# A change to a kernel

A Trainium2 kernel in raw Bass. Each change is traced through the code before it is run; then its result is given, and at the end why.

## The inputs

From the reference program:

~~~python
D_MODEL = 1024
BATCH = 1
SEQ = 512
DEPTH = 2
ATTN_HEAD_DIM = 64
ATTN_HEADS = D_MODEL // 128
ATTN_KV_HEADS = ATTN_HEADS // 4
ROPE_DIM = ATTN_HEAD_DIM // 4
ROPE_THETA = 500000.0
WINDOW = 128
ATTN_BLOCK = 128
MLSTM_HEAD_DIM = 128
MLSTM_HEADS = D_MODEL // 256
MLSTM_CHUNK = 64
CONV_WIDTH = 4
N_EXPERTS = 16
N_GROUPS = 4
EXPERTS_PER_GROUP = N_EXPERTS // N_GROUPS
TOP_K = 2
D_FF_EXPERT = D_MODEL // 2
MOE_BLOCK = 256
EPS = 1e-6
ATTN_Q_W = ATTN_HEADS * ATTN_HEAD_DIM
ATTN_KV_W = ATTN_KV_HEADS * ATTN_HEAD_DIM
MLSTM_W = MLSTM_HEADS * MLSTM_HEAD_DIM
IN_WIDTHS = (ATTN_Q_W, ATTN_KV_W, ATTN_KV_W, 2 * MLSTM_W, MLSTM_W, MLSTM_HEADS, MLSTM_HEADS, MLSTM_W, D_MODEL, D_MODEL)
D_IN = ATTN_Q_W + 2 * ATTN_KV_W + 4 * MLSTM_W + 2 * MLSTM_HEADS + 2 * D_MODEL
kernel_name = "hybrid_swa_mlstm_grouped_moe_trunk"
~~~

The reference program's inputs, by name, type and shape:

~~~text
x: float32 [1, 512, 1024]
c: float32 [1, 1024]
positions: int32 [1, 512]
ada_w: float32 [2, 1024, 6144]
ada_b: float32 [2, 6144]
norm_mix_w: float32 [2, 1024]
norm_ffn_w: float32 [2, 1024]
w_in: float32 [2, 1024, 4872]
b_igate: float32 [2, 4]
b_fgate: float32 [2, 4]
q_norm_w: float32 [2, 64]
k_norm_w: float32 [2, 64]
sinks: float32 [2, 8]
conv_w: float32 [2, 4, 1024]
conv_b: float32 [2, 1024]
mlstm_norm_w: float32 [2, 512]
w_attn_up: float32 [2, 512, 1024]
w_mlstm_up: float32 [2, 512, 1024]
w_out: float32 [2, 1024, 1024]
router_w: float32 [1024, 16]
router_bias: float32 [16]
w_gate: float32 [2, 16, 1024, 512]
w_up: float32 [2, 16, 1024, 512]
w_down: float32 [2, 16, 512, 1024]
~~~

## The kernel

This version passes the check below. Parts that the changes do not touch are left out, as marked.

~~~python
from contextlib import ExitStack
import numpy as np
import concourse.bass as bass
from concourse import mybir
ALU = mybir.AluOpType
ACT = mybir.ActivationFunctionType
F32 = mybir.dt.float32
BF16 = mybir.dt.bfloat16
I32 = mybir.dt.int32
U32 = mybir.dt.uint32
AX = mybir.AxisListType
P = 128
# ... lines 13 to 15 left out
MB = 64
RING = 6
BUF = 3
HEAD_ADA = 4
STREAM = [(0, c) for c in range(HEAD_ADA, 12)] + [(1, c) for c in range(HEAD_ADA)]
N_OWN = 8
ADA_AT = {("mqk", 3): 0, ("mqk", 5): 1, ("mqk", 7): 2, ("mv", 1): 3, ("mv", 3): 4, ("mo", 1): 5, ("mo", 3): 6,
          ("ya", 1): 7, ("yb", 1): 8, ("yb", 3): 9, ("yb", 5): 10, ("yb", 7): 11}
# ... lines 24 to 30 stand in the diff
    for m in range(8):
        o += [("mqk", m)]
# ... lines 33 to 55 left out
def trunk(nc, x, c, positions, ada_w, ada_b, norm_mix_w, norm_ffn_w, w_in, b_igate, b_fgate,
          q_norm_w, k_norm_w, sinks, conv_w, conv_b, mlstm_norm_w, w_attn_up, w_mlstm_up, w_out,
          router_w, router_bias, w_gate, w_up, w_down, out):
    _, S, D = x.shape
    DEPTH = ada_w.shape[0]
    NT = S // P
    KD = D // P
# ... lines 63 to 67 left out
    HM = b_igate.shape[1]
    DM = 128
    E = router_w.shape[1]
    NG = 4
    EG = E // NG
# ... lines 73 to 79 left out
    GI = group_order(NT, HM, HM)
# ... lines 81 to 83 left out
    with ExitStack() as ctx:
        def sb(name, shape, dt=F32):
            return ctx.enter_context(nc.sbuf_tensor(name, shape, dt))
        ring = sb("weight_ring", [P, RING, 4096])
        xs = sb("x_tokens", [P, NT, D])
        regA = sb("regA", [P, NT * D])
        hT = sb("h_features", [P, KD, S])
        regB = sb("regB", [P, 6 * S])
        regP = sb("regP", [P, 2 * 2 * 512])
# ... lines 93 to 95 left out
        xn = regA[:, :].rearrange("p (i d) -> p i d", i=NT)
# ... lines 97 to 110 left out
        prm = regP[:, 1024:1024 + P]
        crow = regP[0:KD, 1024 + P:1024 + 2 * P]
        rt = regP[:, 0:1024]
# ... lines 114 to 129 left out
        yb = mflat[:, 3072:3584]
        zeros = vaug[:, :, :, :].rearrange("p a b c -> p (a b c)")[:, 0:D]
        rows4 = mflat[0:HM, D:D + 6 * S].rearrange("p (r t) -> p r t", r=6)
        yg = [hT[:, :, :].rearrange("p a b -> p (a b)").rearrange("p (i d) -> p i d", i=NT), xn]
# ... lines 134 to 145 left out
        ident = sb("ident", [P, P])
# ... lines 147 to 161 left out
        pc = sb("param_cols", [P, P])
        modc = sb("mod_cols", [P, 48])
        modn = sb("next_mod_cols", [P, 16])
        A1 = sb("scale1", [P, KD])
# ... lines 166 to 168 left out
        g2bc = sb("g2_rows", [P, 512])
# ... lines 170 to 183 left out
        Mb = sb("assigned_bf16", [P, NT, E], BF16)
        slot_u = sb("slot_index", [P, 2, NT], U32)
        wsel = sb("gate_weights", [P, 2, NT])
        tabs = sb("block_tables", [1, 64], I32)
        ps = [ctx.enter_context(nc.psum_tensor(f"bank{b}", [P, 512], F32)) for b in range(8)]
# ... lines 189 to 219 stand in the diff
        xn_ready, qk_ready, qk_sq = lsem("xn_ready"), lsem("qk_ready"), lsem("qk_sq")
        s_ready, s_read, m_ready, e_ready, p_norm, pt_ready, pt_evac, o_ready, o_evac = (lsem(n) for n in (
            "s_ready", "s_read", "m_ready", "e_ready", "p_norm", "pt_ready", "pt_evac", "o_ready", "o_evac"))
        rows_ready = lsem("rows_ready")
        gates_f, stack_zero = lsem("gates_f"), lsem("stack_zero")
        ma_ready, ma_act, w_ready, mb_ready, ic_ready, c_upd, hm_ready = (lsem(n) for n in (
# ... lines 226 to 236 stand in the diff
            return ap[bass.ds(l, 1)]
# ... lines 238 to 245 left out
        def item(l, name):
            if name in COLS:
                c0, w = COLS[name]
                return slot(name, 8, w), cols8(w_in, l, c0, w)
            if name in ("wo0", "wo1"):
                r = 512 * int(name[2])
                return slot(name, 4, D), lay(w_out, l)[:, r:r + 512, :].rearrange("a (k p) n -> p (a k) n", p=P)
            return slot(name, 4, D), cols8({"ya": w_attn_up, "yb": w_mlstm_up}[name], l, 0, D)
        def of(w, l, e):
            return w.rearrange("l e (k p) f -> (l e) p k f", p=P)[bass.ds(l * E + e, 1)].rearrange("a p k f -> p (a k) f")
        def blocks_through(eng, e):
# ... lines 257 to 271 stand in the diff
        def wait_head(eng, sem, t, each, k):
            if isinstance(t, int):
# ... lines 274 to 288 stand in the diff
            def params(l):
                def rows(dst, src):
                    sp.dma_start(dst, src).then_inc(params_in, 16)
# ... lines 292 to 307 left out
            with nc.allow_non_contiguous_dma(reason="positions by token"):
                sp.dma_start(rt[:, 0:NT].bitcast(I32), positions.rearrange("a (i p) -> p (a i)", p=P)).then_inc(const_in, 16)
# ... lines 310 to 318 stand in the diff
            params(0)
            sp.dma_start(xs[:, :, :], x.rearrange("a (i p) d -> p (a i) d", p=P)).then_inc(x_in, 16)
# ... lines 321 to 334 stand in the diff
                    if n:
                        sp.wait_ge(mid_ready, n)
                    sp.dma_start(ada_w8[:, 1:KD, :], src[:, 1:KD, :]).then_inc(ada_in, 16)
# ... lines 338 to 348 stand in the diff
                load_ada(0)
                with sp.If(l == 0):
                    sp.wait_ge(zeroed, 3)
# ... lines 352 to 376 stand in the diff
                    sp.dma_start(up_w[p], of(w_up, l, e)).then_inc(w_gu[p], 16)
                def load_expert(p, e):
                    wait_reg(sp, gu_ready, blocks_through(sp, e - BUF))
                    load_gate(p, e)
                    load_up(p, e)
# ... lines 382 to 389 stand in the diff
                load_gate(1, 1)
                load_ada(11)
                sp.wait_ge(mid_ready, len(STREAM))
                sp.dma_start(xs[:, :, :], xsave.rearrange("(i p) d -> p i d", p=P)).then_inc(x_back, 16)
# ... lines 394 to 400 left out
                sp.wait_ge(pj_ready, GI[("rl", 0)] + 1)
# ... lines 402 to 407 stand in the diff
                for e in range(E // BUF * BUF, E):
# ... lines 409 to 423 stand in the diff
            po = nc.gpsimd
# ... lines 425 to 457 left out
            def power(n, dst, src):
                pool.wait_ge(pow_ask, n)
                w = src.shape[1]
                po.tensor_tensor(dst, src, nhalf[:, 0:w], ALU.pow).then_inc(pow_done, 1)
            def head_power(t):
                for i in range(NT):
# ... lines 464 to 471 stand in the diff
                for i in range(NT):
# ... lines 473 to 487 left out
                through(pool, "wo", 2 * NT - 1)
# ... lines 489 to 501 stand in the diff
                with pool.Fori(1, E // BUF) as i:
                    for p in range(BUF):
# ... lines 504 to 517 stand in the diff
            act.wait_ge(dve_const, 1)
            ac.activation(sinr[:, :, :].rearrange("p i f -> p (i f)"), rt[:, 64:96], ACT.Sin).then_inc(act_const, 1)
            ac.activation(cosr[:, :, :].rearrange("p i f -> p (i f)"), rt[:, 96:128], ACT.Sin).then_inc(act_const, 1)
            act.wait_ge(c_cols, 1)
# ... lines 522 to 531 left out
            def head_rows(t):
                for j in range(HEAD_ADA):
                    wait_head(act, head_sum, t, HEAD_ADA, j + 1)
                    if j >= 2:
                        wait_head(act, head_bc, t, HEAD_ADA, j - 1)
# ... lines 537 to 554 stand in the diff
                    ac.activation(small[:, 512:640], bank[:, 0:128], ACT.Square).then_inc(free, 1)
                bank, free = ready(act, "gates")
                act.wait_ge(head_bc, HEAD_ADA)
# ... lines 558 to 586 left out
                def att_exp(u):
                    n, g = u // HKV, u % HKV
                    lo = 0 if n else P
                    act.wait_ge(m_ready, u + 1)
                    a = att[:, u % 2, :]
                    for h in range(4):
                        ac.activation(prob[:, u % 2, h, lo:256], prob[:, u % 2, h, lo:256], ACT.Exp,
                                      bias=a[:, 4 + h:5 + h], accum_out=a[:, 8 + h:9 + h])
# ... lines 595 to 652 left out
                def m_act_b(u):
                    c_, h = u // HM, u % HM
                    act.wait_ge(mb_ready, u + 1)
                    if c_ > 0:
                        if u >= HM + 2:
                            act.wait_ge(c_upd, u - 1)
                        ac.activation(icb[:, u % 2, :], ps[4 + u % 2][:, 256:256 + DM + 1], ACT.Copy,
                                      scale=colR[:, c_, 1, h:h + 1]).then_inc(ic_ready, 1)
# ... lines 661 to 680 left out
                for k in range(1, KD, 2):
                    bank, free = ready(act, "h2T", k)
                    ac.activation(hT[:, k, :], bank[:, :], ACT.Identity, scale=A2[:, k:k + 1],
                                  bias=modc[:, 24 + k:25 + k]).then_inc(free, 1)
# ... lines 685 to 687 left out
                bank, free = ready(act, "lg")
# ... lines 689 to 694 stand in the diff
                        last = ac.activation(xT[:, k, :], ps[2][:, MB * k:MB * k + MB], ACT.Identity,
                                             scale=A2[:, k:k + 1], bias=modc[:, 24 + k:25 + k])
                    last.then_inc(xt_evac_a, 1)
# ... lines 698 to 733 left out
                wait_reg(act, xg_in[0], ((nb + 4) // 2) * 16)
# ... lines 735 to 741 stand in the diff
            pe.wait_ge(const_in, 16 * 4)
            pe.wait_ge(pool_const, 2)
            te.transpose(ps[2][:, 0:KD], crow, ident[0:KD, 0:KD]).then_inc(c_cols, 1)
            pe.wait_ge(act_const, 3)
            pe.wait_ge(dve_const, 3)
            def column_sums(bank, rows):
                for q in range(4):
                    ins = te.matmul(bank[:, q:q + 1], rows[:, P * q:P * q + P], ones[:, 0:1], start=True, stop=True)
# ... lines 750 to 756 stand in the diff
                        pe.wait_ge(head_in[j], 16)
# ... lines 758 to 763 left out
                        ins.then_inc(head_sum, 1)
# ... lines 765 to 775 stand in the diff
                        pe.wait_ge(pj_free[g % 2], g // 2)
                    return pj[g % 2]
                def mod_sum(n):
                    pe.wait_ge(mid_ready, n + 1)
                    bank = take("ada", n)
                    if STREAM[n][1] in (4, 5, 10, 11):
                        ins = te.matmul(bank[:, :], ones[:, :], sum_buf(n), start=True, stop=True)
# ... lines 783 to 799 stand in the diff
                        ins = te.matmul(bank[:, 0:w], hT[:, k, P * i:P * i + P], wv[:, k, :], start=(k == 0), stop=(k == KD - 1))
# ... lines 801 to 815 stand in the diff
                    g = k % 4
                    ins = te.matmul(bank[32 * g:32 * g + 32, :], wgz[:, k, :], hT[:, k, :], start=(k < 4), stop=(k >= 4))
                ins.then_inc(pj_ready, 1)
                def qk_transposes(i):
                    pe.wait_ge(qk_ready, i + 1)
                    for name, c0, n in (("qT", 0, 4), ("kT", 4, 2)):
# ... lines 822 to 824 left out
                        ins.then_inc(pj_ready, 1)
# ... lines 826 to 832 stand in the diff
                    if u >= 1:
# ... lines 834 to 950 left out
                pe.wait_ge(merged_ready, 8)
# ... lines 952 to 959 stand in the diff
                                            slot(f"wo{k // 4}", 4, D)[:, k % 4, 512 * h:512 * h + 512], start=(k == 0), stop=(k == KD - 1))
                        ins.then_inc(pj_ready, 1)
# ... lines 962 to 987 left out
                for j in range(NT):
                    ins = te.matmul(bank[:, E * NT:E * NT + E], onesb[:, :], Mb[:, j, :], start=(j == 0), stop=(j == NT - 1))
# ... lines 990 to 995 stand in the diff
                        ins = te.transpose(ps[(2, 6)[k % 2]][:, MB * k:MB * k + MB], xg[p][:, P * k:P * k + P],
                                           ident[MB * p:MB * p + MB, MB * p:MB * p + MB])
                    ins.then_inc(xt_ready, 1)
# ... lines 999 to 1051 left out
                pe.wait_ge(ht_evac, nb)
                pe.wait_ge(y_taken, nb)
                last = (E - 1) % BUF
                wait_reg(pe, w_dn[last], (l + 1) * (HELD[last] * DN[last]))
# ... lines 1056 to 1062 stand in the diff
            cstep = [0]
            def clink(ins):
# ... lines 1065 to 1103 left out
            def hlink(ins):
                hn[0] += 1
                ins.then_inc(head_step, 1)
                dve.wait_ge(head_step, hn[0])
            def head_norm(t, i):
                wait_head(dve, head_sq, t, NT, i + 1)
                hlink(ve.tensor_scalar(ss[:, i:i + 1], ss[:, i:i + 1], 1.0 / D, EPS, ALU.mult, ALU.add))
# ... lines 1111 to 1117 stand in the diff
                ve.sem_inc(mod_ready, 1)
# ... lines 1119 to 1130 stand in the diff
                    n[0] += 1
                    ins.then_inc(dve_step, 1)
                    dve.wait_ge(dve_step, n[0])
# ... lines 1134 to 1137 left out
                def mod_chunk(n):
# ... lines 1139 to 1142 left out
                    elif j in (4, 5):
                        h = j - 4
# ... lines 1145 to 1151 stand in the diff
                    ve.sem_inc(free, 1)
                    if j == 9:
                        link(ve.tensor_tensor(modc[:, 24:40], modc[:, 24:40], pc[:, 84:100], ALU.add))
                        link(ve.scalar_tensor_tensor(A2[:, :], modc[:, 32:40], 1.0, pc[:, 8:16], ALU.add, ALU.mult))
                def sum_ada(n):
# ... lines 1157 to 1160 left out
                        link(ve.scalar_tensor_tensor(acc, ada_w8[:, k, :], cz[:, k, 0:1], acc, ALU.mult, ALU.add))
                    ve.sem_inc(mid_ready, 1)
# ... lines 1163 to 1171 stand in the diff
                    dve.wait_ge(pj_free[g % 2], g // 2 + 1)
                    dve.wait_ge(pj_free[1 - g % 2], (g - 1) // 2 + 1)
# ... lines 1174 to 1210 left out
                def att_max(u):
                    nb_, g = u // HKV, u % HKV
                    lo = 0 if nb_ else P
# ... lines 1214 to 1311 left out
                def m_state(u):
# ... lines 1313 to 1320 left out
                    kv = ps[6 + u % 2][:, 0:DM + 1]
# ... lines 1322 to 1327 left out
                def m_finish(c_):
# ... lines 1329 to 1339 left out
                    mo = mo_t[:, c_, :].rearrange("p (h n) -> p h n", h=HM)
# ... lines 1341 to 1365 left out
                for j in range(8):
# ... lines 1367 to 1370 left out
                    ve.sem_inc(free, 1)
                    ve.sem_inc(tb_sum, 1)
                    if ("yb", j) in ADA_AT:
                        mod_chunk(ADA_AT["yb", j])
                    if j % 2 == 0:
                        sum_ada(N_OWN + j // 2)
                dve.wait_ge(x_back, 16)
                for i in range(NT):
                    for h in range(2):
                        bank, free = ready(dve, "wo", 2 * i + h)
                        link(ve.scalar_tensor_tensor(regP[:, 0:512], bank[:, :], 0.5, g1bc[:, 512 * h:512 * h + 512], ALU.mult, ALU.mult))
                        ve.sem_inc(free, 1)
                        link(ve.tensor_tensor(xs[:, i, 512 * h:512 * h + 512], xs[:, i, 512 * h:512 * h + 512], regP[:, 0:512], ALU.add))
                    ve.sem_inc(x_upd, 1)
# ... lines 1385 to 1394 left out
                s_, sel = r(0, 64), r(64, 64)
# ... lines 1396 to 1422 left out
                og, tmp, red, ing, o1, o2 = r(256, 16), r(272, 16), r(288, 4), r(292, 16), r(308, 16), r(324, 16)
                first_max(og, gs, tmp, red)
                big = r(340, 64)
                link(ve.tensor_tensor(big.rearrange("p (g j) -> p g j", j=EG), v4, og.unsqueeze(2).to_broadcast([P, NT * NG, EG]), ALU.mult))
                link(ve.tensor_reduce(ing.rearrange("p (i j) -> p i j", j=EG), big.rearrange("p (i g j) -> p i j g", g=NG, j=EG), AX.X, ALU.add))
# ... lines 1428 to 1448 stand in the diff
                link(ve.tensor_copy(cnt, bank[:, 0:80]))
                link(ve.tensor_tensor(cmp.rearrange("p (e k) -> p e k", k=7), cnt[:, 64:80].unsqueeze(2).to_broadcast([P, E, 7]),
                                      thr[:, :].unsqueeze(1).to_broadcast([P, E, 7]), ALU.is_gt))
                link(ve.tensor_reduce(nbk, cmp.rearrange("p (e k) -> p e k", k=7), AX.X, ALU.add))
# ... lines 1453 to 1466 stand in the diff
                link(ve.tensor_reduce(rt[0:1, 512:544], tb32.rearrange("p (b e) -> p b e", e=E), AX.X, ALU.add))
                ve.tensor_copy(tabs[0:1, 0:32], rt[0:1, 512:544])
# ... lines 1469 to 1474 stand in the diff
                    for k in range(1, KD, 2):
                        last = ve.tensor_scalar(xT[:, k, :], ps[6][:, MB * k:MB * k + MB], A2[:, k:k + 1], modc[:, 24 + k:25 + k], ALU.mult, ALU.add)
                    last.then_inc(xt_evac_d, 1)
# ... lines 1478 to 1483 stand in the diff
                ve.tensor_tensor(hx, ps[3][64:P, :], hsil[64:P, :], ALU.mult).then_inc(hx_ready, 1)
                dve.wait_ge(xt_ready, 2)
                xt_dve()
                with dve.Fori(0, nb1) as b:
# ... lines 1488 to 1492 left out
                    dve.wait_ge(y_ready, b + 1)
                    dve.wait_ge(y_out, b * 32 + 32)
                    y_row()
# ... lines 1496 to 1521 stand in the diff
        "q_norm_w", "k_norm_w", "sinks", "conv_w", "conv_b", "mlstm_norm_w", "w_attn_up", "w_mlstm_up",
        "w_out", "router_w", "router_bias", "w_gate", "w_up", "w_down"]
def kernel(**inputs):
# ... lines 1525 to 1528 left out
    for name in _INS:
        a = np.ascontiguousarray(inputs[name])
        arrays[f"in_{name}_dram"] = a
        args.append(nc.dram_tensor(f"in_{name}_dram", a.shape, mybir.dt.from_np(a.dtype), kind="ExternalInput").ap())
    args.append(nc.dram_tensor("out_0_dram", inputs["x"].shape, F32, kind="ExternalOutput").ap())
# ... lines 1534 to 1536 left out
~~~

## The check

Each version is built for the chip and then run in the instruction-level simulator with its race detector on. The run must end, and the outputs must be finite and agree with the reference within bounds. A version can fail by a data race, a semaphore race, a deadlock, NaN or inf, wrong values, a read of memory that it has not written, or a refusal by the build. The simulator fills memory that was never written with NaN and refuses most reads of bytes that still belong to an earlier tile.

## Change 1, to the kernel above

~~~diff
--- before.py
+++ after.py
@@ -24,7 +24,7 @@
 def group_order(NT, NH, HM):
     def sums(name, i):
         return [("ada", ADA_AT[name, i])] if (name, i) in ADA_AT else []
-    o = [("h1T", k) for k in range(8)]
+    o = []
     for i in range(NT):
         o += [("q", i), ("kv", i)]
     o += [("gates", 0)]
@@ -189,31 +189,36 @@
         pj = ps[0:2]
         att_s = [ps[2], ps[3]]
         att_t = [ps[4], ps[5]]
-        cleared = []
+        mix_sems, moe_sems = [], []
         def lsem(name):
             s = ctx.enter_context(nc.semaphore(name))
-            cleared.append(s)
+            mix_sems.append(s)
+            return s
+        def esem(name):
+            s = ctx.enter_context(nc.semaphore(name))
+            moe_sems.append(s)
             return s
         def gsem(name):
             return ctx.enter_context(nc.semaphore(name))
         const_in, pool_const, dve_const, act_const = (gsem(n) for n in (
             "const_in", "pool_const", "dve_const", "act_const"))
-        zeroed, rows_zeroed, c_cols, x_in, meet_a, meet_b = (gsem(n) for n in (
-            "zeroed", "rows_zeroed", "c_cols", "x_in", "meet_a", "meet_b"))
+        zeroed, rows_zeroed, c_cols, x_in = (gsem(n) for n in ("zeroed", "rows_zeroed", "c_cols", "x_in"))
+        mix_done, mix_cleared, moe_done, moe_cleared = (gsem(n) for n in ("mix_done", "mix_cleared", "moe_done", "moe_cleared"))
         params_in, scattered = gsem("params_in"), gsem("scattered")
         head_in = [gsem(f"head_in{n}") for n in range(HEAD_ADA)]
         head_sum, head_row, head_bc, head_read, param_cols, mod_ready = (gsem(n) for n in (
             "head_sum", "head_row", "head_bc", "head_read", "param_cols", "mod_ready"))
         head_sq, head_ask, head_pow, head_xn, head_step = (gsem(n) for n in (
             "head_sq", "head_ask", "head_pow", "head_xn", "head_step"))
-        yg_in = [gsem(f"yg_in{i}") for i in range(NT)]
+        yg_in = [[gsem(f"yg_in{k}_{i}") for i in range(NT)] for k in range(2)]
         w_dn = [gsem(f"w_down{p}") for p in range(BUF)]
         HELD = [len(range(p, E, BUF)) for p in range(BUF)]
-        early_in = {n: gsem(f"{n}_in") for n in ("q", "kv", "mqk0")}
-        item_in = {n: lsem(f"{n}_in") for n in ("mqk1", "mv", "mo", "ga0", "ga1", "ya", "yb", "gb0", "gb1", "wo0", "wo1")}
+        item_in = {n: lsem(f"{n}_in") for n in ("q", "kv", "mqk0", "mqk1", "mv", "mo", "ga0", "ga1", "ya", "yb",
+                                                "gb0", "gb1", "wo0", "wo1")}
         x_kept = gsem("x_kept_out")
         ada_in, x_back = lsem("ada_in"), lsem("x_back")
-        xg_in, y_out = [lsem("xg_in0"), lsem("xg_in1")], lsem("y_out")
+        xg_in, y_out = [esem("xg_in0"), esem("xg_in1")], esem("y_out")
+        g2_in, h1_ready, h1_free = lsem("g2_in"), lsem("h1_ready"), lsem("h1_free")
         pj_ready, mid_ready = lsem("pj_ready"), lsem("mid_ready")
         pj_free = [lsem("pj_free0"), lsem("pj_free1")]
         dve_step, pow_ask, pow_done = (lsem(n) for n in ("dve_step", "pow_ask", "pow_done"))
@@ -226,11 +231,11 @@
             "ma_ready", "ma_act", "w_ready", "mb_ready", "ic_ready", "c_upd", "hm_ready"))
         tb_sum, merged_ready, x_upd, ffn_sq = (lsem(n) for n in ("tb_sum", "merged_ready", "x_upd", "ffn_sq"))
         conv_in, conv_z, conv_t = lsem("conv_in"), lsem("conv_z"), lsem("conv_t")
-        routed, tables, combined = lsem("routed"), lsem("tables"), lsem("combined")
+        routed, tables, combined = lsem("routed"), lsem("tables"), esem("combined")
         xt_ready, xt_evac_a, xt_evac_d, gu_ready, sil_ready, hx_ready, ht_ready, ht_evac, y_ready, y_taken = (
-            lsem(n) for n in ("xt_ready", "xt_evac_a", "xt_evac_d", "gu_ready", "sil_ready", "hx_ready",
+            esem(n) for n in ("xt_ready", "xt_evac_a", "xt_evac_d", "gu_ready", "sil_ready", "hx_ready",
                               "ht_ready", "ht_evac", "y_ready", "y_taken"))
-        w_gu = [lsem(f"w_gate_up{p}") for p in range(BUF)]
+        w_gu = [esem(f"w_gate_up{p}") for p in range(BUF)]
         DN = (16, 32, 16)
         out_done, passed = gsem("out_done"), gsem("passed")
         def lay(ap, l):
@@ -257,15 +262,14 @@
             return eng.value_load(tabs[0:1, bass.ds(e + 32, 1)], min_val=1, max_val=MAXB)
         def through(eng, name, i):
             eng.wait_ge(pj_ready, GI[(name, i)] + 1)
-        def arrived(eng, l, name):
-            if name in early_in:
-                wait_reg(eng, early_in[name], l * 16 + 16)
-            else:
-                eng.wait_ge(item_in[name], 16)
+        def arrived(eng, name):
+            eng.wait_ge(item_in[name], 16)
         def ready(eng, name, i=0):
             g = GI[(name, i)]
             eng.wait_ge(pj_ready, g + 1)
             return pj[g % 2], pj_free[g % 2]
+        def h1_bank(i, half):
+            return ps[4 + 2 * (i % 2) + half]
         def wait_reg(eng, sem, value):
             eng.wait_ge(sem, value)
             eng.sem_inc(passed, 1)
@@ -274,15 +278,11 @@
                 eng.wait_ge(sem, t * each + k)
             else:
                 wait_reg(eng, sem, t * each + k)
-        def layer_end(eng, l, mine):
-            eng.sem_inc(meet_a, 1)
-            wait_reg(eng, meet_a, l * 5 + 5)
-            for s in mine:
-                eng.sem_clear(s)
-            eng.sem_inc(meet_b, 1)
-            wait_reg(eng, meet_b, l * 5 + 5)
-        def share(n):
-            return cleared[n::5]
+        def start_layer(eng, l):
+            wait_reg(eng, mix_cleared, l + 1)
+        def start_experts(eng, l):
+            eng.sem_inc(mix_done, 1)
+            wait_reg(eng, moe_cleared, l + 1)
         block = ctx.enter_context(nc.Block())
         @block.sync
         def _(sp):
@@ -310,9 +310,9 @@
             sp.dma_start(rbias[:, :], router_bias.rearrange("(a e) -> a e", a=1).to_broadcast([P, E])).then_inc(const_in, 16)
             def load_head(j):
                 sp.dma_start(head_w[j], cols8(ada_w, 0, 512 * j, 512)).then_inc(head_in[j], 16)
-            def load_early(l, name):
+            def load(l, name):
                 dst, src = item(l, name)
-                sp.dma_start(dst, src).then_inc(early_in[name], 16)
+                sp.dma_start(dst, src).then_inc(item_in[name], 16)
             load_head(0)
             sp.wait_ge(zeroed, 2)
             sp.dma_start(rwz[:, :, 0:E], router_w.rearrange("(k p) e -> p k e", p=P)).then_inc(const_in, 16)
@@ -321,14 +321,15 @@
             for j in range(1, HEAD_ADA):
                 load_head(j)
             for name in ("q", "kv", "mqk0"):
-                load_early(0, name)
+                load(0, name)
+            sp.wait_ge(head_sum, HEAD_ADA)
+            for name in ("mqk1", "mv", "mo"):
+                load(0, name)
+            sp.sem_inc(mix_cleared, 1)
             with sp.Fori(0, DEPTH) as l:
                 nxt = nc.s_assert_within(l + 1, 1, DEPTH - 1, skip_runtime_bounds_check_because="used where l < DEPTH - 1 only")
-                sp.dma_start(g2bc[0:64, :], lay(ada_b, l)[:, 5 * D:5 * D + 512].to_broadcast([64, 512])).then_inc(y_out, 16)
-                sp.dma_start(g2bc[64:P, :], lay(ada_b, l)[:, 5 * D + 512:6 * D].to_broadcast([64, 512])).then_inc(y_out, 16)
-                def load(name):
-                    dst, src = item(l, name)
-                    sp.dma_start(dst, src).then_inc(item_in[name], 16)
+                sp.dma_start(g2bc[0:64, :], lay(ada_b, l)[:, 5 * D:5 * D + 512].to_broadcast([64, 512])).then_inc(g2_in, 16)
+                sp.dma_start(g2bc[64:P, :], lay(ada_b, l)[:, 5 * D + 512:6 * D].to_broadcast([64, 512])).then_inc(g2_in, 16)
                 def load_ada(n):
                     ahead, c_ = STREAM[n]
                     src = cols8(ada_w, DEPTH - 1 if ahead else l, 512 * c_, 512)
@@ -338,11 +339,6 @@
                     if 1 <= n <= N_OWN:
                         through(sp, "ada", n - 1)
                     sp.dma_start(ada_w8[:, 0:1, :], src[:, 0:1, :]).then_inc(ada_in, 16)
-                with sp.If(l == 0):
-                    sp.wait_ge(head_sum, HEAD_ADA)
-                load("mqk1")
-                load("mv")
-                load("mo")
                 wait_reg(sp, head_xn, l * NT + NT)
                 sp.dma_start(xsave.rearrange("(i p) d -> p i d", p=P), xs[:, :, :]).then_inc(x_kept, 16)
                 wait_reg(sp, x_kept, l * 16 + 16)
@@ -352,25 +348,29 @@
                     sp.dma_start(xd.rearrange("(n p) d -> p n d", p=P),
                                  zeros.unsqueeze(1).to_broadcast([P, ROWS // P, D])).then_inc(rows_zeroed, 16)
                 through(sp, "q", NT - 1)
-                load("ga0")
+                load(l, "ga0")
+                wait_reg(sp, moe_done, l * 4 + 4)
+                for done in moe_sems:
+                    sp.sem_clear(done)
+                sp.sem_inc(moe_cleared, 1)
                 load_ada(1)
                 load_ada(2)
                 through(sp, "mqk", 7)
-                load("ga1")
+                load(l, "ga1")
                 load_ada(3)
                 load_ada(4)
                 through(sp, "mv", NT - 1)
-                load("ya")
+                load(l, "ya")
                 load_ada(5)
                 load_ada(6)
                 through(sp, "mo", NT - 1)
-                load("yb")
+                load(l, "yb")
                 load_ada(7)
                 load_ada(8)
                 through(sp, "ga", 3)
-                load("gb0")
+                load(l, "gb0")
                 through(sp, "ga", 7)
-                load("gb1")
+                load(l, "gb1")
                 def load_gate(p, e):
                     sp.dma_start(gate_w[p], of(w_gate, l, e)).then_inc(w_gu[p], 16)
                 def load_up(p, e):
@@ -382,8 +382,8 @@
                 through(sp, "ya", 7)
                 load_gate(0, 0)
                 through(sp, "hmT", NT - 1)
-                load("wo0")
-                load("wo1")
+                load(l, "wo0")
+                load(l, "wo1")
                 load_ada(9)
                 load_ada(10)
                 through(sp, "gb", 3)
@@ -402,6 +402,10 @@
                 load_gate(2, 2)
                 sp.wait_ge(xt_ready, 1)
                 load_up(2, 2)
+                wait_reg(sp, mix_done, l * 4 + 4)
+                for done in mix_sems:
+                    sp.sem_clear(done)
+                sp.sem_inc(mix_cleared, 1)
                 with sp.Fori(1, E // BUF) as i:
                     for p in range(BUF):
                         load_expert(p, i * BUF + p)
@@ -409,15 +413,19 @@
                     load_expert(e % BUF, e)
                 with sp.If(l < DEPTH - 1):
                     wait_reg(sp, gu_ready, blocks_through(sp, E - 3))
-                    load_early(nxt, "q")
-                    load_early(nxt, "kv")
+                    load(nxt, "q")
+                    load(nxt, "kv")
                     wait_reg(sp, y_ready, blocks_through(sp, E - 2))
-                    load_early(nxt, "mqk0")
+                    load(nxt, "mqk0")
+                    wait_reg(sp, gu_ready, blocks_through(sp, E - 1))
+                    load(nxt, "mqk1")
+                    load(nxt, "mv")
+                    wait_reg(sp, y_ready, blocks_through(sp, E - 1))
+                    load(nxt, "mo")
                 with sp.If(l == DEPTH - 1):
                     for i in range(NT):
                         sp.wait_ge(combined, i + 1)
                         sp.dma_start(out[0, P * i:P * i + P, :], xs[:, i, :]).then_inc(out_done, 16)
-                layer_end(sp, l, share(0))
             sp.wait_ge(out_done, 16 * NT)
         @block.gpsimd
         def _(pool):
@@ -464,8 +472,10 @@
                     wait_head(pool, head_ask, t, NT, i + 1)
                     po.tensor_tensor(rs[:, i:i + 1], ss[:, i:i + 1], nhalf[:, 0:1], ALU.pow).then_inc(head_pow, 1)
             head_power(0)
+            pool.sem_inc(moe_done, 1)
             with pool.Fori(0, DEPTH) as l:
-                pool.wait_ge(pj_ready, GI[("h1T", KD - 1)] + 1)
+                start_layer(pool, l)
+                pool.wait_ge(h1_ready, 2 * NT)
                 po.memset(rstack[:, :], 0.0).then_inc(stack_zero, 1)
                 for i in range(NT):
                     power(1 + i, rsq[:, 0:10], ssq[:, 0:10])
@@ -489,13 +499,14 @@
                 load_down(2, 2)
                 pool.wait_ge(xn_ready, NT)
                 pool.wait_ge(rows_zeroed, 16)
-                for k in range(2):
-                    pool.wait_ge(routed, 2 + k)
+                for k in (1, 0):
+                    pool.wait_ge(routed, 3 - k)
                     for i in range(NT):
                         po.indirect_dma_start(out=xd, out_offset=bass.IndirectOffsetOnAxis(ap=slot_u[:, k, i:i + 1], axis=0),
                                               in_=xn[:, i, :], in_offset=None).then_inc(scattered, 16)
                 pool.wait_ge(tables, 1)
                 nb = po.value_load(tabs[0:1, 47:48], min_val=E, max_val=MAXB)
+                start_experts(pool, l)
                 def next_down(p, e):
                     wait_reg(pool, y_ready, blocks_through(po, e - BUF))
                     load_down(p, e)
@@ -504,14 +515,14 @@
                         next_down(p, i * BUF + p)
                 for e in range(E // BUF * BUF, E):
                     next_down(e % BUF, e)
-                wait_reg(pool, y_out, nb * 32 + 32)
-                for i in range(NT):
-                    for k in range(2):
+                for k in range(2):
+                    wait_reg(pool, y_out, (nb if k else blocks_through(po, E - 2)) * 32 + 32)
+                    for i in range(NT):
                         po.indirect_dma_start(out=yg[k][:, i, :], out_offset=None, in_=xd,
-                                              in_offset=bass.IndirectOffsetOnAxis(ap=slot_u[:, k, i:i + 1], axis=0)).then_inc(yg_in[i], 16)
+                                              in_offset=bass.IndirectOffsetOnAxis(ap=slot_u[:, k, i:i + 1], axis=0)).then_inc(yg_in[k][i], 16)
                 with pool.If(l < DEPTH - 1):
                     head_power(l + 1)
-                layer_end(pool, l, share(1))
+                pool.sem_inc(moe_done, 1)
         @block.scalar
         def _(act):
             ac = nc.scalar
@@ -537,18 +548,26 @@
                     ac.activation(mrow[:, j % 2, :], pj[j % 2][:, :], ACT.Copy).then_inc(head_row, 1)
             head_norm(0, lambda i: act.wait_ge(x_in, 16))
             head_rows(0)
+            act.sem_inc(moe_done, 1)
             with act.Fori(0, DEPTH) as l:
+                start_layer(act, l)
                 wait_reg(act, mod_ready, l + 1)
-                for k in range(1, KD, 2):
-                    bank, free = ready(act, "h1T", k)
-                    ac.activation(hT[:, k, :], bank[:, :], ACT.Identity, scale=A1[:, k:k + 1],
-                                  bias=modc[:, k:k + 1]).then_inc(free, 1)
+                def h1_evac(i):
+                    act.wait_ge(h1_ready, 2 * i + 1)
+                    for k in range(4):
+                        ins = ac.activation(hT[:, k, P * i:P * i + P], h1_bank(i, 0)[:, P * k:P * k + P], ACT.Identity, scale=A1[:, k:k + 1],
+                                            bias=modc[:, k:k + 1])
+                    ins.then_inc(h1_free, 1)
+                h1_evac(0)
+                h1_evac(1)
                 for i in range(NT):
                     bank, free = ready(act, "q", i)
                     ac.activation(qk_rows[:, i, 0:512], bank[:, :], ACT.Copy)
                     if i >= 1:
                         act.wait_ge(qk_sq, i)
                     ac.activation(small[:, 0:512], bank[:, :], ACT.Square).then_inc(free, 1)
+                    if i + 2 < NT:
+                        h1_evac(i + 2)
                     bank, free = ready(act, "kv", i)
                     ac.activation(qk_rows[:, i, 512:640], bank[:, 0:128], ACT.Copy)
                     ac.activation(v_rows[:, i, :], bank[:, 128:256], ACT.Copy)
@@ -689,6 +708,7 @@
                 ac.activation(rt[:, 0:64], bank[:, 0:64], ACT.Exp, scale=-1.0).then_inc(free, 1)
                 act.wait_ge(tables, 1)
                 nb = ac.value_load(tabs[0:1, 47:48], min_val=E, max_val=MAXB)
+                start_experts(act, l)
                 nb1 = ac.value_load(tabs[0:1, 48:49], min_val=E - 1, max_val=MAXB - 1)
                 def xt_act():
                     for k in range(0, KD, 2):
@@ -735,7 +755,7 @@
                 wait_reg(act, xg_in[1], ((nb + 3) // 2) * 16)
                 with act.If(l < DEPTH - 1):
                     head_norm(l + 1, lambda i: act.wait_ge(combined, i + 1))
-                layer_end(act, l, share(2))
+                act.sem_inc(moe_done, 1)
         @block.tensor
         def _(pe):
             te = nc.tensor
@@ -750,7 +770,7 @@
                 return ins
             def param_columns(t):
                 wait_head(pe, params_in, t, 14 * 16, 14 * 16)
-                te.transpose(ps[4][:, 0:P], prm[:, :], ident[:, :]).then_inc(param_cols, 1)
+                te.transpose(ps[2][:, 0:P], prm[:, :], ident[:, :]).then_inc(param_cols, 1)
             def head_mods():
                 for j in range(HEAD_ADA + 1):
                     if j < HEAD_ADA:
@@ -765,11 +785,14 @@
                     if j >= 1:
                         pe.wait_ge(head_row, j)
                         if j >= 3:
-                            pe.wait_ge(head_read, j - 2)
+                            pe.wait_ge(head_read, j - 1)
                         column_sums(ps[2 + (j - 1) % 2], mrow[:, (j - 1) % 2, :]).then_inc(head_bc, 1)
             param_columns(0)
+            pe.wait_ge(head_read, 1)
             head_mods()
+            pe.sem_inc(moe_done, 1)
             with pe.Fori(0, DEPTH) as l:
+                start_layer(pe, l)
                 def take(name, i=0):
                     g = GI[(name, i)]
                     if g >= 2:
@@ -783,17 +806,16 @@
                     else:
                         ins = column_sums(bank, sum_buf(n))
                     ins.then_inc(pj_ready, 1)
-                wait_reg(pe, head_xn, l * NT + NT)
-                for k in range(KD):
-                    bank = take("h1T", k)
-                    for i in range(NT):
-                        ins = te.transpose(bank[:, P * i:P * i + P], xn[:, i, P * k:P * k + P], ident[:, :])
-                    ins.then_inc(pj_ready, 1)
-                g = GI[("h1T", KD - 1)]
-                pe.wait_ge(pj_free[g % 2], g // 2 + 1)
-                pe.wait_ge(pj_free[1 - g % 2], (g - 1) // 2 + 1)
+                def h1_transposes(i):
+                    wait_reg(pe, head_xn, l * NT + i + 1)
+                    if i >= 2:
+                        pe.wait_ge(h1_free, 2 * i - 2)
+                    for k in range(KD):
+                        ins = te.transpose(h1_bank(i, k // 4)[:, P * (k % 4):P * (k % 4) + P], xn[:, i, P * k:P * k + P], ident[:, :])
+                        if k % 4 == 3:
+                            ins.then_inc(h1_ready, 1)
                 def token_group(name, i, w):
-                    arrived(pe, l, name)
+                    arrived(pe, name)
                     bank = take(name, i)
                     wv = slot(name, 8, w)
                     for k in range(KD):
@@ -801,15 +823,20 @@
                     ins.then_inc(pj_ready, 1)
                 def feature_group(name, m, rhs, kn, w):
                     part = name if w == D else f"{name}{m // (w // P)}"
-                    arrived(pe, l, part)
+                    arrived(pe, part)
                     bank = take(name, m)
                     wv = slot(part, kn, w)
                     c0 = P * (m % (w // P))
                     for k in range(kn):
                         ins = te.matmul(bank[:, :], wv[:, k, c0:c0 + P], rhs[:, k, :], start=(k == 0), stop=(k == kn - 1))
                     ins.then_inc(pj_ready, 1)
-                for i in range(NT):
+                h1_transposes(0)
+                h1_transposes(1)
+                for i in range(NT):
+                    pe.wait_ge(h1_free, 2 * i + 2)
                     token_group("q", i, 512)
+                    if i + 2 < NT:
+                        h1_transposes(i + 2)
                     token_group("kv", i, 256)
                 bank = take("gates")
                 for k in range(KD):
@@ -826,7 +853,7 @@
                 def att_scores(u):
                     n, g = u // HKV, u % HKV
                     if u == 0:
-                        pe.wait_ge(head_read, HEAD_ADA)
+                        pe.wait_ge(head_read, HEAD_ADA + 1)
                     gi = GI[("kT", n)]
                     pe.wait_ge(pj_free[gi % 2], gi // 2 + 1)
                     pe.wait_ge(pj_free[(gi - 1) % 2], (gi - 1) // 2 + 1)
@@ -952,8 +979,8 @@
                 for i in range(NT):
                     for h in range(2):
                         if h == 0 and i == 0:
-                            arrived(pe, l, "wo0")
-                            arrived(pe, l, "wo1")
+                            arrived(pe, "wo0")
+                            arrived(pe, "wo1")
                         bank = take("wo", 2 * i + h)
                         for k in range(KD):
                             ins = te.matmul(bank[:, :], merged[:, k, P * i:P * i + P],
@@ -990,6 +1017,7 @@
                 ins.then_inc(pj_ready, 1)
                 pe.wait_ge(tables, 1)
                 nb = te.value_load(tabs[0:1, 47:48], min_val=E, max_val=MAXB)
+                start_experts(pe, l)
                 nb1 = te.value_load(tabs[0:1, 48:49], min_val=E - 1, max_val=MAXB - 1)
                 def x_transposes(p):
                     for k in range(KD):
@@ -1056,7 +1084,7 @@
                 down(last)
                 with pe.If(l < DEPTH - 1):
                     param_columns(l + 1)
-                layer_end(pe, l, share(3))
+                pe.sem_inc(moe_done, 1)
         @block.vector
         def _(dve):
             ve = nc.vector
@@ -1111,7 +1139,7 @@
                 ve.sem_inc(head_ask, 1)
             def head_cols(t):
                 wait_head(dve, param_cols, t, 1, 1)
-                hlink(ve.tensor_copy(pc[:, :], ps[4][:, 0:P]))
+                hlink(ve.tensor_copy(pc[:, :], ps[2][:, 0:P]))
             def head_mod(raw):
                 hlink(ve.tensor_tensor(modc[:, 0:16], raw, pc[:, 60:76], ALU.add))
                 hlink(ve.scalar_tensor_tensor(A1[:, :], modc[:, 8:16], 1.0, pc[:, 0:8], ALU.add, ALU.mult))
@@ -1119,12 +1147,15 @@
             for i in range(NT):
                 head_norm(0, i)
             head_cols(0)
+            ve.sem_inc(head_read, 1)
             for j in range(HEAD_ADA):
                 dve.wait_ge(head_bc, j + 1)
                 hlink(ve.tensor_copy(modc[:, 4 * j:4 * j + 4], ps[2 + j % 2][:, 0:4]))
                 ve.sem_inc(head_read, 1)
             head_mod(modc[:, 0:16])
+            dve.sem_inc(moe_done, 1)
             with dve.Fori(0, DEPTH) as l:
+                start_layer(dve, l)
                 n = [0]
                 asks = [0]
                 def link(ins):
@@ -1145,7 +1176,7 @@
                         link(ve.tensor_tensor(g1bc[:, 512 * h:512 * h + 512], bank[:, :], g1bc[:, 512 * h:512 * h + 512], ALU.add))
                     elif j in (10, 11):
                         r = 64 * (j - 10)
-                        dve.wait_ge(y_out, 32)
+                        dve.wait_ge(g2_in, 32)
                         link(ve.tensor_tensor(g2bc[r:r + 64, :], bank[r:r + 64, :], g2bc[r:r + 64, :], ALU.add))
                     else:
                         link(ve.tensor_copy(modc[:, 4 * j:4 * j + 4], bank[:, 0:4]))
@@ -1163,9 +1194,12 @@
                 ve.memset(conv_u[:, :, 0:3], 0.0)
                 ve.tensor_scalar(wmc[:, :], pc[:, 56:60], 0.5, None, ALU.mult)
                 link(ve.tensor_scalar(wqk[:, 0, :], wqk[:, 0, :], HD ** -0.5, None, ALU.mult))
-                for k in range(0, KD, 2):
-                    bank, free = ready(dve, "h1T", k)
-                    ve.tensor_scalar(hT[:, k, :], bank[:, :], A1[:, k:k + 1], modc[:, k:k + 1], ALU.mult, ALU.add).then_inc(free, 1)
+                for i in range(NT):
+                    dve.wait_ge(h1_ready, 2 * i + 2)
+                    for k in range(4, KD):
+                        ins = ve.tensor_scalar(hT[:, k, P * i:P * i + P], h1_bank(i, 1)[:, P * (k - 4):P * (k - 4) + P], A1[:, k:k + 1], modc[:, k:k + 1],
+                                               ALU.mult, ALU.add)
+                    ins.then_inc(h1_free, 1)
                 nh = HQ + HKV
                 for i in range(NT):
                     g = GI[("kv", i)]
@@ -1428,21 +1462,15 @@
                 first_max(o1, ing, tmp, red)
                 link(ve.scalar_tensor_tensor(ing, o1, NEG, ing, ALU.mult, ALU.add))
                 first_max(o2, ing, tmp, red)
-                E1, E2 = r(404, 64), r(468, 64)
-                for Ek, ok in ((E1, o1), (E2, o2)):
-                    for i in range(NT):
-                        ins = ve.tensor_tensor(Ek[:, E * i:E * i + E].rearrange("p (g j) -> p g j", j=EG),
-                                               og[:, 4 * i:4 * i + 4].unsqueeze(2).to_broadcast([P, NG, EG]),
-                                               ok[:, 4 * i:4 * i + 4].unsqueeze(1).to_broadcast([P, NG, EG]), ALU.mult)
+                one, ms = r(404, 64), r(468, 64)
+                link(ve.tensor_tensor(o1, o1, o2, ALU.add))
+                for i in range(NT):
+                    ins = ve.tensor_tensor(one[:, E * i:E * i + E].rearrange("p (g j) -> p g j", j=EG),
+                                           og[:, 4 * i:4 * i + 4].unsqueeze(2).to_broadcast([P, NG, EG]),
+                                           o1[:, 4 * i:4 * i + 4].unsqueeze(1).to_broadcast([P, NG, EG]), ALU.mult)
                 link(ins)
-                link(ve.tensor_tensor(Mb[:, :, :].rearrange("p i e -> p (i e)"), E1, E2, ALU.add))
+                link(ve.tensor_copy(Mb[:, :, :].rearrange("p i e -> p (i e)"), one))
                 ve.sem_inc(routed, 1)
-                for k, Ek in enumerate((E1, E2)):
-                    link(ve.tensor_tensor(big, s_, Ek, ALU.mult))
-                    link(ve.tensor_reduce(wsel[:, k, :], big.rearrange("p (i e) -> p i e", e=E), AX.X, ALU.add))
-                link(ve.tensor_tensor(red, wsel[:, 0, :], wsel[:, 1, :], ALU.add))
-                link(ve.reciprocal(red, red))
-                link(ve.tensor_tensor(wsel[:, :, :], wsel[:, :, :], red.unsqueeze(1).to_broadcast([P, 2, NT]), ALU.mult))
                 bank, free = ready(dve, "rank")
                 cmp, nbk, cum, base = r(532, 112), r(644, 16), r(660, 16), r(676, 16)
                 cnt = r(692, 80)
@@ -1453,14 +1481,19 @@
                 link(ve.tensor_scalar(nbk, nbk, 1.0, None, ALU.add))
                 link(ve.tensor_tensor_scan(cum, ones[:, 0:E], nbk, 0.0, ALU.mult, ALU.add))
                 link(ve.tensor_tensor(base, cum, nbk, ALU.subtract))
-                link(ve.tensor_scalar(base, base, float(MB), None, ALU.mult))
+                link(ve.tensor_scalar(base, base, float(MB), 1.0, ALU.mult, ALU.add))
                 link(ve.tensor_tensor(cnt[:, 0:64].rearrange("p (i e) -> p i e", e=E), cnt[:, 0:64].rearrange("p (i e) -> p i e", e=E),
                                       base.unsqueeze(1).to_broadcast([P, NT, E]), ALU.add))
-                for k, Ek in enumerate((E1, E2)):
-                    link(ve.tensor_tensor(big, cnt[:, 0:64], Ek, ALU.mult))
-                    link(ve.tensor_reduce(red, big.rearrange("p (i e) -> p i e", e=E), AX.X, ALU.add))
-                    link(ve.tensor_copy(slot_u[:, k, :], red))
-                    ve.sem_inc(routed, 1)
+                by_token = lambda a: a.rearrange("p (i e) -> p i e", e=E)
+                lo, hi = r(776, 4), r(772, 4)
+                link(ve.tensor_tensor(ms, cnt[:, 0:64], one, ALU.mult))
+                link(ve.tensor_reduce(hi, by_token(ms), AX.X, ALU.max))
+                link(ve.tensor_scalar(slot_u[:, 1, :], hi, 1.0, None, ALU.subtract))
+                ve.sem_inc(routed, 1)
+                link(ve.tensor_reduce(lo, by_token(ms), AX.X, ALU.add))
+                link(ve.tensor_tensor(lo, lo, hi, ALU.subtract))
+                link(ve.tensor_scalar(slot_u[:, 0, :], lo, 1.0, None, ALU.subtract))
+                ve.sem_inc(routed, 1)
                 tb32 = rt[0:1, 0:512]
                 link(ve.tensor_tensor(tb32.rearrange("p (b e) -> p b e", e=E), cum[0:1, :].unsqueeze(1).to_broadcast([1, 32, E]),
                                       ioe[:, :].unsqueeze(2).to_broadcast([1, 32, E]), ALU.is_le))
@@ -1469,6 +1502,14 @@
                 ve.tensor_copy(tabs[0:1, 32:48], cum[0:1, :])
                 link(ve.tensor_scalar(tabs[0:1, 48:49], cum[0:1, E - 1:E], 1.0, None, ALU.subtract))
                 ve.sem_inc(tables, 1)
+                for k, at in enumerate((lo, hi)):
+                    link(ve.tensor_tensor(by_token(big), by_token(ms), at.unsqueeze(2).to_broadcast([P, NT, E]), ALU.is_equal))
+                    link(ve.tensor_tensor(big, big, s_, ALU.mult))
+                    link(ve.tensor_reduce(wsel[:, k, :], by_token(big), AX.X, ALU.add))
+                link(ve.tensor_tensor(red, wsel[:, 0, :], wsel[:, 1, :], ALU.add))
+                link(ve.reciprocal(red, red))
+                link(ve.tensor_tensor(wsel[:, :, :], wsel[:, :, :], red.unsqueeze(1).to_broadcast([P, 2, NT]), ALU.mult))
+                start_experts(dve, l)
                 nb = ve.value_load(tabs[0:1, 47:48], min_val=E, max_val=MAXB)
                 nb1 = ve.value_load(tabs[0:1, 48:49], min_val=E - 1, max_val=MAXB - 1)
                 def xt_dve():
@@ -1478,6 +1519,7 @@
                 def y_row():
                     ve.tensor_tensor(yb, ps[5][:, :], g2bc[:, :], ALU.mult).then_inc(y_taken, 1)
                 ve.sem_inc(y_taken, 1)
+                ve.sem_inc(y_out, 32)
                 dve.wait_ge(xt_ready, 1)
                 xt_dve()
                 dve.wait_ge(sil_ready, 1)
@@ -1496,26 +1538,30 @@
                 dve.wait_ge(y_ready, nb)
                 dve.wait_ge(y_out, nb * 32)
                 y_row()
-                def combine(i):
-                    dve.wait_ge(yg_in[i], l * 32 + 32)
-                    for k in range(2):
-                        hlink(ve.scalar_tensor_tensor(xs[:, i, :], yg[k][:, i, :], wsel[:, k, i:i + 1], xs[:, i, :], ALU.mult, ALU.add))
-                    ve.sem_inc(combined, 1)
+                def combine(k, i):
+                    dve.wait_ge(yg_in[k][i], l * 16 + 16)
+                    hlink(ve.scalar_tensor_tensor(xs[:, i, :], yg[k][:, i, :], wsel[:, k, i:i + 1], xs[:, i, :], ALU.mult, ALU.add))
                 ve.sem_clear(head_step)
                 with dve.If(l < DEPTH - 1):
                     hn[0] = 0
                     head_cols(l + 1)
                     head_mod(modn[:, :])
                     for i in range(NT):
-                        combine(i)
+                        combine(0, i)
+                    for i in range(NT):
+                        combine(1, i)
+                        ve.sem_inc(combined, 1)
                         if i:
                             head_norm(l + 1, i - 1)
                     head_norm(l + 1, NT - 1)
                 with dve.If(l == DEPTH - 1):
                     hn[0] = 0
                     for i in range(NT):
-                        combine(i)
-                layer_end(dve, l, share(4))
+                        combine(0, i)
+                    for i in range(NT):
+                        combine(1, i)
+                        ve.sem_inc(combined, 1)
+                dve.sem_inc(moe_done, 1)
 def program(nc, args):
     trunk(nc, *args)
 _INS = ["x", "c", "positions", "ada_w", "ada_b", "norm_mix_w", "norm_ffn_w", "w_in", "b_igate", "b_fgate",
~~~

### Trace

1. The diff, hunk by hunk.
- `group_order`: `h1T` leaves the `pj` bank order.
- Semaphores: one cleared list becomes `mix_sems` and `moe_sems`. `yg_in` becomes 2 x NT. `g2_in`, `h1_ready` and `h1_free` are new. `layer_end` gives way to `start_layer` and `start_experts`.
- SP: the `mqk1`, `mv`, `mo` loads move before the loop and to the layer tail. SP performs both clears. The `g2bc` loads count on `g2_in`.
- Pool: scatters run k=1 then k=0, and gathers are split by k with an earlier wait for k=0.
- ACT, PE, DVE: h1 runs by token through `ps[4..7]`. Parameter columns move to `ps[2]`, with `head_read` one higher.
- DVE routing: `E1`/`E2` become `one` and `ms`, with `lo` and `hi` at 776 and 772. Gate weights are computed after `tables`. `y_out` is seeded with 32, and `combine` goes by k.

2. Do the phase handshakes count right? Pool, ACT, PE and DVE each increment `moe_done` once before the loop, giving 4, and once per layer. SP waits `l * 4 + 4`: 4, then 8. `mix_done` gets four increments from `start_experts`, and SP waits 4, then 8. `mix_cleared` is 1 before the loop and 2 after layer 0's clear, and `start_layer` asks for 1, then 2. SP waits for `moe_done` after loading `ga0`, while the other engines need `moe_cleared` only at `start_experts`. No cycle appears.

3. Does a clear erase live increments? `load_gate(0, 0)` increments `w_gu[0]` after SP's moe clear in SP's own order. The next layer's `q` load follows the mix clear. `y_out`'s seed follows `start_experts(dve, l)`. These close.

4. h1 banks: i=0 uses `ps[4]`,`ps[5]`; i=1 uses `ps[6]`,`ps[7]`; i=2 reuses 4 and 5 after `pe.wait_ge(h1_free, 2)`. Can both counts come from one engine? DVE could finish i=0 and i=1 before ACT finishes i=0, but the q group for i=0 has waited 2 and PE runs `h1_transposes(2)` only after it. DVE could supply both of those counts: its i=1 evacuation needs `h1_ready` 4, and `h1_transposes(1)` precedes the q group. So `h1_free` = 2 can be met by DVE's two increments while ACT's half of `hT` for i=0 is unwritten. This is a real ambiguous wait: q(0) may read, and `ps[4]` may be rewritten, too early. It is schedule-dependent.

5. `head_read`: param copy gives 1, then 2 to 5. At j=3 PE waits 2, the read of column group 0, whose bank `ps[2]` is reused. At j=4 it waits 3. `HEAD_ADA + 1` is 5. Closed.

6. `slot_u`: with `base + 1`, `ms` holds slot+1 for the two chosen experts and 0 elsewhere. `hi` is the maximum and `lo` is sum minus maximum. Slots rise with expert index, so k=0 names an expert at most E-2. `routed` goes 1, 2, 3; the pool waits 2 for k=1 and 3 for k=0. The gather wait on `blocks_through(po, E - 2) * 32 + 32` covers the k=0 rows. Whether `hT` holds an expert buffer rests on left-out lines.

7. Do the operands of the moved gate-weight block survive until it runs? It sits after `tables` and reads `ms`, `s_`, `lo`, `hi`:
`link(ve.tensor_tensor(by_token(big), by_token(ms), at.unsqueeze(2)..., ALU.is_equal))`
`link(ve.tensor_tensor(big, big, s_, ALU.mult))`
Between their making and this read stands `tb32 = rt[0:1, 0:512]`, written in full by the `is_le` operation. Then `rt[0:1, 512:544]` is written by the reduce.
`s_` is `r(0, 64)` and `ms` is `r(468, 64)`. The definition of `r` is left out, but ACT's sigmoid input goes to `rt[:, 0:64]`, the place of `s_`, and all offsets fit the 1024-wide `rt`. Read that way, partition 0 loses `s_` (0 to 63) and all of `ms` (468 to 531). `lo` and `hi` at 772 to 779 survive. In the old code the weights were finished before `tb32`, so `s_` and `E2` were dead there.

8. Values on partition 0. Columns 468 to 511 of `tb32` are 0 or 1. Token tile i=0 reads 468 to 483, i=1 reads 484 to 499, i=2 reads 500 to 515, i=3 reads 516 to 531, the latter partly or wholly block-to-expert counts, at most 16. They are compared with slot+1 values that usually run to hundreds. For tile 1 only 0 and 1 are available, and a match needs `lo` = 1, slot 0, which belongs to the first token of expert 0; tile 1's `hi` is larger than that. So `big` is 0 for both k, and both `wsel` entries are 0.
Then `red` = 0 + 0 and `link(ve.reciprocal(red, red))` gives inf. The product with `wsel` is 0 x inf = NaN. `combine` multiplies it into `xs[0, 1, :]`, and that token's output row is NaN. Nothing schedule-dependent enters: every operation is linked on DVE in this order.

9. What replaced the barrier before the next layer's `g2bc` load? SP's tail for l=0 ends with `wait_reg(sp, y_ready, blocks_through(sp, E - 1))` and `load(nxt, "mo")`. The next iteration at once issues `sp.dma_start(g2bc[0:64, :], ...)`. DVE's last `y_row()` reads `g2bc` after its own wait on `y_ready` nb and on `y_out` nb*32. Nothing makes SP wait for that read; `y_taken` and `moe_done` are not waited on before the write. This is an unordered write against a read, at the end of layer 0, later than step 8.

10. Other places: `dve.wait_ge(g2_in, 32)` covers both loads. `yg_in[k][i]` goes 16 per layer and matches `l * 16 + 16`. New scratch ends at 780, inside 1024.

11. Ranking. The ambiguous `h1_free` wait needs DVE two token tiles ahead of ACT, so it is possible. The `g2bc` race is structural but arises at the end of layer 0. The overwrite of `ms` and `s_` on partition 0 holds on every schedule and yields inf at the reciprocal during layer 0's routing, before the experts run. The forecast is non-finite values, with the data race on `g2bc` as the nearest alternative.

Verdict before the run: it produces NaN or inf (chance of passing: 4 in 100).

### Result

The version failed with a semaphore race.

~~~text
SemaphoreRace: PE (I-1691) waits for semaphore $162 h1_free >= 2, which can be met by Activation (I-985) (incremented it to 1), Activation (I-990) (incremented it to 2) and also by DVE (I-3284) (incremented it to 3), DVE (I-3289) (incremented it to 4): on hardware the wait may pass after either.
~~~

## Trying a fix

Step 4 found it: I-985 and I-990 on Activation, or I-3284 and I-3289 on DVE, satisfy PE's h1_free >= 2. Each evacuating engine needs its own semaphore, at both PE waits. Steps 7 and 9 name separate faults, mended alongside: partition-0 scratch and g2bc.

~~~diff
--- before.py
+++ after.py
@@ -219,5 +219,6 @@
         ada_in, x_back = lsem("ada_in"), lsem("x_back")
         xg_in, y_out = [esem("xg_in0"), esem("xg_in1")], esem("y_out")
-        g2_in, h1_ready, h1_free = lsem("g2_in"), lsem("h1_ready"), lsem("h1_free")
+        g2_in, h1_ready = lsem("g2_in"), lsem("h1_ready")
+        h1_free = [lsem("h1_free0"), lsem("h1_free1")]
         pj_ready, mid_ready = lsem("pj_ready"), lsem("mid_ready")
         pj_free = [lsem("pj_free0"), lsem("pj_free1")]
@@ -423,4 +424,5 @@
                     wait_reg(sp, y_ready, blocks_through(sp, E - 1))
                     load(nxt, "mo")
+                    wait_reg(sp, y_taken, blocks_through(sp, E - 1) + 1)
                 with sp.If(l == DEPTH - 1):
                     for i in range(NT):
@@ -558,5 +560,5 @@
                         ins = ac.activation(hT[:, k, P * i:P * i + P], h1_bank(i, 0)[:, P * k:P * k + P], ACT.Identity, scale=A1[:, k:k + 1],
                                             bias=modc[:, k:k + 1])
-                    ins.then_inc(h1_free, 1)
+                    ins.then_inc(h1_free[0], 1)
                 h1_evac(0)
                 h1_evac(1)
@@ -810,5 +812,6 @@
                     wait_reg(pe, head_xn, l * NT + i + 1)
                     if i >= 2:
-                        pe.wait_ge(h1_free, 2 * i - 2)
+                        pe.wait_ge(h1_free[0], i - 1)
+                        pe.wait_ge(h1_free[1], i - 1)
                     for k in range(KD):
                         ins = te.transpose(h1_bank(i, k // 4)[:, P * (k % 4):P * (k % 4) + P], xn[:, i, P * k:P * k + P], ident[:, :])
@@ -834,5 +837,6 @@
                 h1_transposes(1)
                 for i in range(NT):
-                    pe.wait_ge(h1_free, 2 * i + 2)
+                    pe.wait_ge(h1_free[0], i + 1)
+                    pe.wait_ge(h1_free[1], i + 1)
                     token_group("q", i, 512)
                     if i + 2 < NT:
@@ -1200,5 +1204,5 @@
                         ins = ve.tensor_scalar(hT[:, k, P * i:P * i + P], h1_bank(i, 1)[:, P * (k - 4):P * (k - 4) + P], A1[:, k:k + 1], modc[:, k:k + 1],
                                                ALU.mult, ALU.add)
-                    ins.then_inc(h1_free, 1)
+                    ins.then_inc(h1_free[1], 1)
                 nh = HQ + HKV
                 for i in range(NT):
@@ -1463,5 +1467,6 @@
                 link(ve.scalar_tensor_tensor(ing, o1, NEG, ing, ALU.mult, ALU.add))
                 first_max(o2, ing, tmp, red)
-                one, ms = r(404, 64), r(468, 64)
+                one, ms, sv = r(404, 64), r(780, 64), r(844, 64)
+                link(ve.tensor_copy(sv, s_))
                 link(ve.tensor_tensor(o1, o1, o2, ALU.add))
                 for i in range(NT):
@@ -1505,5 +1510,5 @@
                 for k, at in enumerate((lo, hi)):
                     link(ve.tensor_tensor(by_token(big), by_token(ms), at.unsqueeze(2).to_broadcast([P, NT, E]), ALU.is_equal))
-                    link(ve.tensor_tensor(big, big, s_, ALU.mult))
+                    link(ve.tensor_tensor(big, big, sv, ALU.mult))
                     link(ve.tensor_reduce(wsel[:, k, :], by_token(big), AX.X, ALU.add))
                 link(ve.tensor_tensor(red, wsel[:, 0, :], wsel[:, 1, :], ALU.add))
~~~

Each h1_free count now has one incrementing engine, one per token tile. The y_taken wait, seed plus all blocks, orders the last g2bc read before the reload. Scratch grows to column 908 of 1024, clear of tb32, if r indexes rt as is likely. One more semaphore is used. Left-out aliases remain the main risk: qk_rows against xn, hT against expert buffers, and rt after tables. A pass is somewhat more likely than not. Chance of passing: 57 in 100.

The patched version failed with a data race.

~~~text
RaceCondition: Single-core race (core 0)
WRITE(regA) without proper synchronization with prior op READ(regA) which is PE instruction #99, but this WRITE is only synchronized with PE instructions through #90.
Prior Instruction I-1756 :  PE Matmult wait:S[h1_free1]>=2 out=[dt.float32@bank6_set:[[512, 128], [1, 128]]] in=[dt.float32@ident_set:[[128, 128], [1, 128]], dt.float32@regA_set+3072:[[4096, 128], [1, 128]]] start_tensor_calc=True stop_tensor_calc=True is_transpose=True tile_size=(128, 128) tile_position=(0, 0) 
Current Instruction I-1015 : ACT Activation out=[dt.float32@regA_set+3072:[[4096, 128], [1, 128]]] in=[dt.float32@bank1_set+128:[[512, 128], [1, 128]], 0, 1, 0] func=ActivationFunctionType.Copy 
~~~

### A second try, on top of the first

The run shows the h1_free fault gone; another that it hid now shows. PE I-1756, waiting h1_free1 >= 2, is in h1_transposes(3): it reads xn[:, 3, 0:128] at regA column 3 x 1024 = 3072. ACT I-1015 copies bank1 columns 128 to 255, the v_rows copy of a kv group, to that place; v_rows therefore lies over xn's tile 3. With i=0, ACT has waited only for kv(0), while PE issues h1_transposes(3) after q(1), later. The change set this off by putting h1_transposes(i + 2) inside the token loop. Every remaining transpose must precede kv(0) on PE, so that its pj_ready covers them; moving v_rows would need left-out lines.

~~~diff
--- before.py
+++ after.py
@@ -840,6 +840,7 @@
                     pe.wait_ge(h1_free[1], i + 1)
                     token_group("q", i, 512)
-                    if i + 2 < NT:
-                        h1_transposes(i + 2)
+                    if i == 0:
+                        for t in range(2, NT):
+                            h1_transposes(t)
                     token_group("kv", i, 256)
                 bank = take("gates")
~~~

PE now issues q(0), transposes 2 and 3, then kv(0), so ACT's wait for kv(0) covers every read of xn. No cycle arises: transposes 3 need only the evacuations of tile 1, which ACT issues before q(0)'s copies and DVE early in its loop. Remaining risk lies in hidden buffers: the early k=0 gather into hT, and the weights read from rt after tables. The odds are about even. Chance of passing: 54 in 100.

The patched version passed the check.

The run confirms the split `h1_free` and the moved transposes together; the patched version was not run on a chip. It cures both reported faults, giving up the overlap of tile 3's transposes with kv(0)'s evacuation. The `g2bc` and scratch hunks were not tested alone, and the scratch one guesses at `r`. "transposes 3 need only the evacuations of tile 1" leaves out a wait: `h1_transposes` also waits on `head_xn`, whose counts ACT makes before its first evacuation. "Every remaining transpose must precede kv(0) on PE" is too strict: a wait by ACT for `h1_ready` >= 2 * NT before its first `v_rows` copy would order that copy too.

## Why change 1 failed

An increment that a wait does not count, and that can help to meet it instead, is safe only if ordered after the wait or after the increments counted; neither held. Before, each h1T bank had its own `pj_free`, and all transposes preceded q(0).

That order also protected `xn`: an overwrite by another engine needs a wait covering its last read.

On a chip, q(0) could read unwritten `hT`, and ACT could overwrite tile 3 before PE reads it. With ACT two tiles ahead, `h1_transposes(2)` could write `ps[5]` while DVE reads it, a collision by the Trainium skill's PSUM page.

The trace in hindsight. Step 4 reached the first cause, and step 11 ranked it wrongly: "The ambiguous `h1_free` wait needs DVE two token tiles ahead of ACT, so it is possible." Either engine may lead, and the run shows ACT supplying both counts. Step 4 closes with "It is schedule-dependent." That holds for the data hazard. The ambiguity does not depend on the schedule, since four increments can precede a wait for 2. It also stands at the head of layer 0, long before routing, and the check fails such a wait in itself.

No step named the race on `regA`. The layout of `v_rows` is in a left-out line, so the printed code could not settle it; the question to raise was whether a write after kv(0) could still reach `xn`, once its transposes ran inside the token loop.

Steps 7 and 8 describe a likely fault, `tb32` over `ms` and `s_`, and step 9 a race on `g2bc`. The patched version mends both, but no run reported either, so the predicted NaN and that race remain unconfirmed.

To carry over. When a change makes two engines increment one semaphore, list every increment that can precede each wait. If one that the wait does not count can help to meet it instead, and is ordered neither after the wait nor after the increments that it counts, the wait is a semaphore race on every schedule and ranks by its place in the program, ahead of later value faults. When a change moves reads of a buffer later, check every write into memory that it shares.
